# A change to a kernel

A Trainium2 kernel in Tile. Each change is traced through the code before it is run; then its result is given, and at the end why.

## The inputs

From the reference program:

~~~python
D_MODEL = 1024
BATCH = 1
SEQ = 512
DEPTH = 2
CTX_LEN = 256
GRID_W = 64
N_DIR = 2
MIX_W = 512
N_BRANCH = 3
HG_HEADS = 4
HG_DK = 128
HG_DV = MIX_W // HG_HEADS
ML_HEADS = 4
ML_DV = MIX_W // ML_HEADS
ML_DQK = ML_DV // 2
LRU_W = MIX_W
LRU_BLOCKS = 8
LRU_BD = LRU_W // LRU_BLOCKS
LRU_C = 8.0
CONV_W = 4
CONV_LEFT = 2
FFN_HIDDEN = ((8 * D_MODEL // 3 + 255) // 256) * 256
CHUNK = 64
EPS = 1e-6
NEG_BIG = -1e30
LB_TINY = 1e-30
IN_SIZES = (
    HG_HEADS * HG_DK,
    HG_HEADS * HG_DV,
    HG_HEADS * HG_DV,
    N_DIR * HG_HEADS * HG_DK,
    ML_HEADS * ML_DQK,
    ML_HEADS * ML_DQK,
    ML_HEADS * ML_DV,
    ML_HEADS * ML_DV,
    N_DIR * ML_HEADS,
    N_DIR * ML_HEADS,
    LRU_W,
    LRU_W,
    N_BRANCH * D_MODEL,
)
N_IN = sum(IN_SIZES)
ML_FGATE_IDX = 9
N_MIX_PARTS = 12
kernel_name = 'hybrid_hgrn2_mlstm_rglru_dit_trunk'
~~~

The reference program's inputs, by name, type and shape:

~~~text
x: float32 [1, 512, 1024]
c: float32 [1, 1024]
ctx: float32 [1, 256, 1024]
c_ctx: float32 [1024]
w_ada: float32 [2, 1024, 6144]
b_ada: float32 [2, 6144]
ln1: float32 [2, 1024]
w_in: float32 [2, 1024, 8208]
b_in: float32 [2, 8208]
hg_lb_raw: float32 [2, 2, 512]
hg_norm: float32 [2, 512]
ml_norm: float32 [2, 512]
conv_w: float32 [2, 4, 512]
conv_b: float32 [2, 512]
lru_gate_w: float32 [2, 2, 2, 8, 64, 64]
lru_gate_b: float32 [2, 2, 2, 512]
lru_lambda: float32 [2, 2, 512]
w_branch: float32 [2, 3, 512, 1024]
w_out: float32 [2, 1024, 1024]
ln2: float32 [2, 1024]
w_ffn_in: float32 [2, 1024, 5632]
w_ffn_out: float32 [2, 2816, 1024]
final_norm: float32 [1024]
~~~

## The kernel

This version passes the check below. Parts that the changes do not touch are left out, as marked.

~~~python
from contextlib import ExitStack
from itertools import chain
import concourse.bass as bass
import concourse.tile as tile
from concourse import mybir
from concourse._compat import with_exitstack
F32 = mybir.dt.float32
F32R = mybir.dt.float32r
I32 = mybir.dt.int32
U8 = mybir.dt.uint8
AF = mybir.ActivationFunctionType
OP = mybir.AluOpType
AX = mybir.AxisListType
D = 1024
NK = 8
CTX = 256
LAT = 512
T = CTX + LAT
NCH = 6
GW = 64
GR = 8
FFN = 2816
HID_PARTS = ((0, 8), (8, 8), (16, 6))
EPS = 1e-6
LRU_C = 8.0
GELU_C = 0.7978845608028654
O_Q, O_V, O_G, O_F = 0, 512, 1024, 1536
O_MQ, O_MK, O_MV, O_MO = 2560, 2816, 3072, 3584
O_IG, O_LX, O_LY, O_GATE = 4096, 4112, 4624, 5136
ORD = ((0, 1, 2, 3, 4, 5), (1, 0, 5, 4, 3, 2))
LEVELS = (1, 2, 4, 8, 16, 32, 64)
BUFS = {
    "q": 2, "F": 4, "K": 4, "Q": 4, "ks": 3, "kt": 2, "sd": 2, "o": 2, "th": 2, "z": 1, "v": 6,
    "bh": 8, "hid": 17, "gt": 3, "ny": 4, "tok": 6, "aw": 12, "jk": 1, "zs": 4, "adar": 2, "xn": 8,
}
M_ORDER = (("kt", T), ("sd", T), ("ks", 384), ("F", T), ("v", T), ("z", T), ("o", T), ("th", T), ("q", T), ("K", T), ("Q", T))
HOIST = 4000
@with_exitstack
def trunk_kernel(ctx: ExitStack, tc: tile.TileContext, a: dict, out: bass.AP):
    nc = tc.nc
    PSUM = bass.MemoryType.PSUM
    const = ctx.enter_context(tc.tile_pool(name="const", bufs=1))
    hp = ctx.enter_context(tc.tile_pool(name="hp", bufs=16))
    wp = ctx.enter_context(tc.tile_pool(name="wp", bufs=2))
    sm = ctx.enter_context(tc.tile_pool(name="sm", bufs=4))
    pp = ctx.enter_context(tc.tile_pool(name="pp", bufs=4, space=PSUM))
    dr = ctx.enter_context(tc.tile_pool(name="dr", bufs=1, space=bass.MemoryType.DRAM))
# ... lines 48 to 50 left out
    def nm(p):
        n_names[0] += 1
        return f"{part[0]}{p}{n_names[0]}"
    pool = [None]
    def S(tag, n=T, dt=F32, p=128):
        return pool[0].tile([p, n], dt, tag=tag, name=nm(tag), bufs=BUFS[tag])
    def phase(name, order=()):
        st = ExitStack()
        pool[0] = st.enter_context(tc.tile_pool(name=name, bufs=1, reuse_waits="tile"))
        for tag, n in order:
            S(tag, n)
        return st
    def H():
        return hp.tile([128, T], F32R, tag="h", name=nm("h"))
    def small(n, tag, p=128, dt=F32, bufs=4):
        return sm.tile([p, n], dt, tag=tag, name=nm(tag), bufs=bufs)
    def acc(dt=F32):
        return pp.tile([128, 512], dt, tag="acc", name=nm("acc"))
    def mx(dt=F32):
        return pp.tile([128, 512], dt, tag="mx", name=nm("mx"), bufs=2)
    def pl(dt=F32):
        return pp.tile([128, 512], dt, tag="pl", name=nm("pl"), bufs=2)
    def dram(shape):
        n = nm("d")
        return dr.tile(shape, F32, tag=n, name=n)
    def raw(ap, off, dims):
        return bass.AP(tensor=ap.tensor, offset=ap.offset + off, ap=[ap.ap[0]] + [list(d) for d in dims])
    V, ACT, G, PE = nc.vector, nc.scalar, nc.gpsimd, nc.tensor
    def ld(o, i):
        nc.sync.dma_start(o, i)
    ii = const.tile([128, 128], I32, name="ii")
    jj = const.tile([128, 128], I32, name="jj")
    G.iota(ii, pattern=[[0, 128]], base=0, channel_multiplier=1)
    G.iota(jj, pattern=[[1, 128]], base=0, channel_multiplier=0)
    ident = const.tile([128, 128], F32, name="ident")
    V.tensor_tensor(ident, ii, jj, op=OP.is_equal)
    ones = const.tile([128, 1], F32, name="ones")
    V.memset(ones, 1.0)
    crow = const.tile([16, 128], F32, name="crow")
    ld(crow[0:8], a["c"].rearrange("b (k p) -> (b k) p", p=128))
    ld(crow[8:16], a["c_ctx"].rearrange("(k p) -> k p", p=128))
    stp = phase("stp")
    tokst, awt = [], {}
    def tok_load(j0, j1):
        for j in range(j0, j1):
            t = S("tok", D)
            ld(t, a["ctx"][0, j * 128:(j + 1) * 128] if j < 2 else a["x"][0, (j - 2) * 128:(j - 1) * 128])
            tokst.append(t)
    def ada_src(l, s, j):
        return a["w_ada"][l][s * 256:(s + 1) * 256, j * 512:(j + 1) * 512].rearrange("(k p) c -> p k c", p=128)
    def aw_load(j):
        awt[j] = []
        for s in range(4):
            w = S("aw", 1024).rearrange("p (k c) -> p k c", k=2)
            ld(w, ada_src(0, s, j))
            awt[j].append(w)
    def rows(ap):
        return ap.rearrange("(r p) -> r p", p=128)
# ... lines 109 to 111 left out
    for l in range(2):
        specs = [
            [("b_ada", rows(a["b_ada"][l]), 48), ("ln1", rows(a["ln1"][l]), 8)],
            [("ln2", rows(a["ln2"][l]), 8), ("conv_w", a["conv_w"][l].rearrange("j (t p) -> (j t) p", p=128), 16),
             ("conv_b", rows(a["conv_b"][l]), 4),
             ("gate_b", a["lru_gate_b"][l].rearrange("d z (t p) -> (d z t) p", p=128), 16),
             ("lam", a["lru_lambda"][l].rearrange("d (t p) -> (d t) p", p=128), 8),
             ("hgn", rows(a["hg_norm"][l]), 4), ("mln", rows(a["ml_norm"][l]), 4)],
            [("b_lo", rows(a["b_in"][l, 0:4096]), 32), ("b_hi", rows(a["b_in"][l, 4112:8208]), 32)],
        ]
        if l == 0:
            specs[2] += [("lb", a["hg_lb_raw"].rearrange("l d (t p) -> (l d t) p", p=128), 16),
                         ("fn", rows(a["final_norm"]), 8)]
        for i, sp_ in enumerate(specs):
            n = sum(s[2] for s in sp_)
            vt_ = const.tile([128, n], F32, name=f"vec{l}{i}")
            vtiles.append((sp_, vt_, n))
            r = 0
            for name, src, k in sp_:
                vec[l][name] = vt_[:, r:r + k]
                r += k
    def vec_dma(i):
        sp_, vt_, n = vtiles[i]
        st = small(128, "vst", bufs=2)
        r = 0
        for name, src, k in sp_:
            ld(st[r:r + k], src)
            r += k
        return st
    def vec_load(i, st=None):
        _, vt_, n = vtiles[i]
        st = st or vec_dma(i)
        ps = pl()
        PE.transpose(ps[:, :n], st[:n], ident[:n, :n])
        V.tensor_copy(vt_, ps[:, :n])
    ps = pl()
    PE.transpose(ps[:, :16], crow, ident[:16, :16])
    csb = const.tile([128, 16], F32, name="csb")
    V.tensor_copy(csb, ps[:, :16])
    csg = const.tile([128, 16], F32, name="csg")
    ACT.activation(csg, csb, AF.Sigmoid)
    V.tensor_tensor(csg, csg, csb, op=OP.mult)
    csk = const.tile([128, 8, 2], F32, name="csk")
    V.tensor_copy(csk, csg.rearrange("p (s k) -> p k s", s=2))
    vst0 = vec_dma(0)
    aw_load(0)
    tok_load(0, 2)
    aw_load(2)
    tok_load(2, 6)
    aw_load(1)
    mod = [const.tile([128, 48, 2], F32, name=f"mod{l}") for l in range(2)]
    def split_w(w, n, wh, wl):
        ACT.activation(wh[:, :n], w[:, :n], AF.Copy)
        V.tensor_tensor(wl[:, :n], w[:, :n], wh[:, :n].bitcast(F32), op=OP.subtract)
    WN = 1088
    def wtiles():
        w = wp.tile([128, WN], F32, tag="w", name=nm("w"), bufs=2)
        wh = wp.tile([128, WN], F32R, tag="wh", name=nm("wh"), bufs=3)
        wl = wp.tile([128, WN], F32R, tag="wl", name=nm("wl"), bufs=3)
        return w, wh, wl
    def wload(src, r0, nk, c0, ncol, extra=None):
        with tc.high_priority(hoist[0]):
            w, wh, wl = wtiles()
            cw = ncol + (extra[1] if extra else 0)
            n = nk * cw
            v = w[:, :n].rearrange("p (k c) -> p k c", k=nk)
            ld(v[:, :, :ncol], src[r0:r0 + nk * 128, c0:c0 + ncol].rearrange("(k p) c -> p k c", p=128))
            if extra:
                ld(v[:, :, ncol:], src[r0:r0 + nk * 128, extra[0]:extra[0] + extra[1]].rearrange("(k p) c -> p k c", p=128))
            split_w(w, n, wh, wl)
        return (wh[:, :n].rearrange("p (k c) -> p k c", k=nk), wl[:, :n].rearrange("p (k c) -> p k c", k=nk))
    def ada_bias(l, j, p2):
        b = vec[l]["b_ada"][:, 4 * j:4 * j + 4]
        V.tensor_tensor(mod[l][:, 4 * j:4 * j + 4, :], p2, b[:, :, None].to_broadcast([128, 4, 2]), op=OP.add)
    def ada_pe(j):
        ps = pl()
        for s in range(4):
            w = awt[j][s]
            for k in range(2):
                kk = 2 * s + k
                PE.matmul(ps[0:2, :], csk[:, kk, :], w[:, k, :], start=kk == 0, stop=kk == 7)
        if j == 0:
            vec_load(0, vst0)
        with tc.high_priority(HOIST):
            rw = S("adar", 512, p=2)
            V.tensor_copy(rw, ps[0:2, :])
            p2 = pl()
            for i in range(4):
                PE.transpose(p2[:, 2 * i:2 * i + 2], rw[:, i * 128:(i + 1) * 128], ident[0:2, 0:2])
            ada_bias(0, j, p2[:, 0:8].rearrange("p (i s) -> p i s", s=2))
    def ada_acc(ac, kk, wv):
        for i in range(2):
            if kk == 0:
                V.tensor_scalar(ac[i], wv, csk[:, kk, i:i + 1], None, op0=OP.mult)
            else:
                V.scalar_tensor_tensor(ac[i], wv, csk[:, kk, i:i + 1], ac[i], op0=OP.mult, op1=OP.add)
    def ada_reduce(l, j, ac):
        p2 = mx()
        for i in range(4):
            for k in range(2):
                PE.matmul(p2[:, 2 * i + k:2 * i + k + 1], ac[k][:, i * 128:(i + 1) * 128], ones, start=True, stop=True)
        ada_bias(l, j, p2[:, 0:8].rearrange("p (i s) -> p i s", s=2))
    def ada_steps(l, js):
        for j in js:
            ac = None
            for s in range(4):
                was, part[0] = part[0], f"ada{l}_{j}_"
                w = wp.tile([128, WN], F32, tag="w", name=nm("w"), bufs=2)
                wv = w[:, :1024].rearrange("p (k c) -> p k c", k=2)
                with tc.high_priority(HOIST):
                    ld(wv, ada_src(l, s, j))
                if s == 0:
                    ac = [S("ny", 512), S("ny", 512)]
                for k in range(2):
                    ada_acc(ac, 2 * s + k, wv[:, k, :])
                if s == 3:
                    ada_reduce(l, j, ac)
                part[0] = was
                yield
    nsc = [[const.tile([128, 8, 2], F32, name=f"nsc{l}{i}") for i in range(2)] for l in range(2)]
    def norm_scale(l, i, m0, m1):
        part = (1, 4)[i]
        lnv = vec[l][("ln1", "ln2")[i]]
        V.scalar_tensor_tensor(nsc[l][i][:, m0:m1], mod[l][:, part * 8 + m0:part * 8 + m1, :], 1.0,
                               lnv[:, m0:m1, None].to_broadcast([128, m1 - m0, 2]), op0=OP.add, op1=OP.mult)
    def rsqrt(o, x, shape, scale, eps, tag):
        n = 1
        for k in shape:
            n *= k
        def small(_, tg, dt=F32):
            t = sm.tile([128, n], dt, tag=tg, name=nm(tg))
            return t.rearrange("p (h c) -> p h c", h=shape[0]) if len(shape) > 1 else t
        h = small(n, tag + "h")
        V.tensor_scalar(h, x, scale, eps, op0=OP.mult, op1=OP.add)
        ti = small(n, tag + "i", dt=I32)
        V.tensor_scalar(ti, h.bitcast(I32), 1, None, op0=OP.logical_shift_right)
        V.tensor_scalar(ti, ti, -1, 0x5F3759DF, op0=OP.mult, op1=OP.add)
        y = ti.bitcast(F32)
        for it in range(3):
            t = small(n, tag + "t")
            V.tensor_tensor(t, y, y, op=OP.mult)
            V.scalar_tensor_tensor(t, t, -0.5, h, op0=OP.mult, op1=OP.mult)
            y2 = o if it == 2 else small(n, tag + "y")
            V.scalar_tensor_tensor(y2, t, 1.5, y, op0=OP.add, op1=OP.mult)
            y = y2
    def log1p_exp_neg_abs(o, x, n, tag):
        e = small(n, tag + "e", bufs=1)
        ACT.activation(e, x, AF.Abs)
        ACT.activation(e, e, AF.Exp, scale=-1.0)
        t = small(n, tag + "u", bufs=1)
        V.tensor_scalar(t, e, 2.0, None, op0=OP.add)
        V.reciprocal(t, t)
        V.tensor_tensor(e, e, t, op=OP.mult)
        y2 = small(n, tag + "v", bufs=1)
        V.tensor_tensor(y2, e, e, op=OP.mult)
# ... lines 267 to 270 left out
        V.scalar_tensor_tensor(p, p, 1.0, e, op0=OP.add, op1=OP.mult)
        V.tensor_scalar(o, p, 2.0, None, op0=OP.mult)
    class Stat:
        def __init__(self, n):
            self.n, self.sq = n, None
        def add(self, x):
            t = S("ny", 512)[:, :self.n]
            ACT.activation(t, x, AF.Square)
            if self.sq is None:
                self.sq = t
            else:
                V.tensor_tensor(self.sq, self.sq, t, op=OP.add)
        def bcast(self):
            nch = self.n // 128
            ps = mx()
            for c in range(nch):
                PE.matmul(ps[:, c:c + 1], self.sq[:, c * 128:(c + 1) * 128], ones, start=True, stop=True)
            rs = small(nch, "nrs")
            rsqrt(rs, ps[:, :nch], (nch,), 1.0 / D, EPS, "nr")
            pb = mx()
            for c in range(nch):
                PE.transpose(pb[:, c * 128:(c + 1) * 128], rs[:, c:c + 1].to_broadcast([128, 128]), ident)
            return pb
    def norm_mod(l, i, xs, st, segs, hv):
        n = st.n
        pb = st.bcast()
        shift = (0, 3)[i]
        for m in range(NK):
            y = S("ny", 512)[:, :n]
            V.tensor_tensor(y, xs[m], pb[:, :n], op=OP.mult)
            for o0, o1, s, view in segs:
                hi, lo = hv(m, o0, o1)
                sc = nsc[l][i][:, m, s:s + 1]
                sh = mod[l][:, shift * 8 + m, s:s + 1]
                yv = y[:, o0:o1]
                if view:
                    yv = view(yv)
                ACT.activation(hi, yv, AF.Identity, scale=sc, bias=sh)
                ACT.activation(yv, yv, AF.Identity, scale=sc, bias=sh)
                V.tensor_tensor(lo, yv, hi.bitcast(F32), op=OP.subtract)
    def dense(w, ah, al, groups, nk=NK, ao=0):
        wh, wl = w
        for off, n in groups:
            ps = acc()
            i = 0
            for k in range(nk):
                for A, B in ((wh, ah), (wh, al), (wl, ah)):
                    PE.matmul(ps[:, :n], A[:, k, :], B[k][:, off - ao:off - ao + n], start=(i == 0), stop=(i == 3 * nk - 1))
                    i += 1
            yield ps[:, :n], off, n
    ALL = ((0, 512), (512, 256))
    HG3 = ((0, 384), (384, 384))
    LATG = ((256, 512),)
    xsp = [dram([128, T]) for m in range(NK)]
    hh = [H() for _ in range(NK)]
    hl = [H() for _ in range(NK)]
    part[0] = "st_"
    trs = small(6, "trs", bufs=1)
    tss = small(6, "tss", bufs=1)
    for g0, g1 in ((0, 2), (2, 6)):
        for c in range(g0, g1):
            junk = S("jk", D)
            ACT.activation(junk, tokst[c], AF.Square, accum_out=tss[:, c:c + 1])
        rsqrt(trs[:, g0:g1], tss[:, g0:g1], (g1 - g0,), 1.0 / D, EPS, "tr")
        for c in range(g0, g1):
            V.tensor_scalar(tokst[c], tokst[c], trs[:, c:c + 1], None, op0=OP.mult)
    ada_pe(0)
    aw_load(3)
    v0w = [wload(a["w_in"][0], kh * 512, 4, O_V, 256) for kh in range(2)]
    ada_pe(2)
    for m0 in (0, 4):
        if m0:
            ada_pe(1)
            ada_pe(3)
        with tc.high_priority(HOIST if m0 else 0):
            norm_scale(0, 0, m0, m0 + 4)
        tp = {}
        for c0, c1, s_ in ((0, 2, 1), (2, 6, 0)):
            n = (c1 - c0) * 128
            for m in range(m0, m0 + 4):
                if s_ and m % 2 == 0:
                    pc = mx()
                tp[m, s_] = pc[:, (m % 2) * 256:(m % 2 + 1) * 256] if s_ else acc()
                for c in range(c0, c1):
                    PE.transpose(tp[m, s_][:, (c - c0) * 128:(c - c0 + 1) * 128], tokst[c][:, m * 128:(m + 1) * 128], ident)
            for m in range(m0, m0 + 4):
                sl = slice(c0 * 128, c1 * 128)
                sc, sh = nsc[0][0][:, m, s_:s_ + 1], mod[0][:, m, s_:s_ + 1]
                ps = tp[m, s_]
                z = S("zs", 512)[:, :n]
                ACT.activation(hh[m][:, sl], ps[:, :n], AF.Identity, scale=sc, bias=sh)
                if s_ or m % 2:
                    ACT.activation(z, ps[:, :n], AF.Identity, scale=sc, bias=sh)
                else:
                    V.tensor_scalar(z, ps[:, :n], sc, sh, op0=OP.mult, op1=OP.add)
                V.tensor_tensor(hl[m][:, sl], z, hh[m][:, sl].bitcast(F32), op=OP.subtract)
    stp.close()
    mlmask = const.tile([128, 2, 128], F32, name="mlmask")
    V.tensor_tensor(mlmask[:, 0], ii, jj, op=OP.is_le)
    V.tensor_tensor(mlmask[:, 1], ii, jj, op=OP.is_ge)
    V.tensor_scalar(mlmask, mlmask, 1.0, 1e30, op0=OP.subtract, op1=OP.mult)
    xr = const.tile([128, 128], I32, name="xr")
    V.tensor_tensor(xr, ii, jj, op=OP.bitwise_xor)
    lmask = {}
    for c in LEVELS:
        lt = small(128, "lt", bufs=2)
        V.tensor_scalar(lt, xr, float(2 * c), None, op0=OP.is_lt)
        lmask[c] = const.tile([128, 128], U8, name=f"lm{c}")
        V.scalar_tensor_tensor(lmask[c], xr, float(c), lt, op0=OP.is_ge, op1=OP.mult)
    rst = const.tile([64, T], F32, name="rst")
    G.memset(rst, 1.0)
    G.memset(rst[0:32].rearrange("p (c t) -> p c t", t=128)[:, :, 0:1], 0.0)
    G.memset(rst[32:64].rearrange("p (c t) -> p c t", t=128)[:, :, 127:128], 0.0)
    Pm = [[const.tile([128, 3, 128], F32, name=f"P{i}{g}") for g in range(2)] for i in range(2)]
    for i in range(2):
        for g in range(2):
            G.memset(Pm[i][g], 0.0)
    for i in range(1, len(vtiles)):
        vec_load(i)
    lb = const.tile([128, 2, 8], F32, name="lb")
    oml = const.tile([128, 2, 8], F32, name="oml")
    lbm = const.tile([128, 2, 8], F32, name="lbm")
    lr = vec[0]["lb"].rearrange("p (l d) -> p l d", l=2)
    lmx = small(8, "lbmx", bufs=1)
    V.tensor_tensor(lmx, lr[:, 0], lr[:, 1], op=OP.max)
    le = small(16, "lbe", bufs=1).rearrange("p (l d) -> p l d", l=2)
    V.tensor_tensor(le, lr, lmx[:, None, :].to_broadcast([128, 2, 8]), op=OP.subtract)
    ACT.activation(le, le, AF.Exp)
    lsum = small(8, "lbs", bufs=1)
    V.tensor_tensor(lsum, le[:, 0], le[:, 1], op=OP.add)
    V.reciprocal(lsum, lsum)
    V.tensor_tensor(le, le, lsum[:, None, :].to_broadcast([128, 2, 8]), op=OP.mult)
    V.tensor_tensor(lb[:, 0], le[:, 0], le[:, 0], op=OP.subtract)
    V.tensor_tensor(lb[:, 1], le[:, 0], le[:, 1], op=OP.add)
    V.tensor_tensor(lb[:, 1], lb[:, 1], le[:, 0], op=OP.subtract)
    V.tensor_scalar(oml, lb, -1.0, 1.0, op0=OP.mult, op1=OP.add)
    V.tensor_scalar(lbm, lb, 1e-30, None, op0=OP.max)
    sp8, nsp8 = [], []
    for l in range(2):
        nb = const.tile([128, 32], F32, name=f"negb{l}")
        V.tensor_scalar(nb, vec[l]["b_lo"], -1.0, None, op0=OP.mult)
        negb[l] = nb
        hb = const.tile([128, 64], F32, name=f"halfb{l}")
# ... lines 414 to 420 left out
        V.tensor_scalar(nl, nl, 0.0, None, op0=OP.max)
        s8 = const.tile([128, 8], F32, name=f"sp8{l}")
        V.tensor_tensor(s8, nl, l1, op=OP.add)
        V.tensor_scalar(s8, s8, LRU_C, None, op0=OP.mult)
        n8 = const.tile([128, 8], F32, name=f"nsp8{l}")
        V.tensor_scalar(n8, s8, -1.0, None, op0=OP.mult)
        sp8.append(s8)
        nsp8.append(n8)
    def bcol(l, c0):
        if c0 < 4096:
            return vec[l]["b_lo"][:, c0 // 128:c0 // 128 + 1]
        i = (c0 - 4112) // 128
        return vec[l]["b_hi"][:, i:i + 1]
    def nbcol(l, c0):
        return negb[l][:, c0 // 128:c0 // 128 + 1]
    def hbcol(l, c0):
        i = c0 // 128 if c0 < 4096 else 32 + (c0 - 4112) // 128
        return halfb[l][:, i:i + 1]
    qs = (nc.sync, nc.scalar)
    def layer(l, hh, hl):
        out_ch = range(NCH) if l == 0 else range(2, NCH)
        t0 = 0 if l == 0 else 256
        OG = ALL if l == 0 else LATG
        OT = slice(t0, T)
        no = T - t0
        c0_, nco = out_ch[0], len(out_ch)
        w_in = a["w_in"][l]
        def proj(c0, groups):
            w = wload(w_in, 0, NK, c0, 128)
            yield from dense(w, hh, hl, groups)
        def proj_tok(c0, ncol, extra, cb, ws=None):
            if ws is None:
                ws = [wload(w_in, kh * 512, 4, c0, ncol, extra) for kh in range(2)]
            n = ncol + (extra[1] if extra else 0)
            for c in range(NCH):
                ps = acc()
                i = 0
                for k in range(NK):
                    wh, wl = ws[k // 4]
                    for A, B in ((hh, wh), (hl, wh), (hh, wl)):
                        PE.matmul(ps[:, :n], A[k][:, c * 128:(c + 1) * 128], B[:, k % 4, :], start=(i == 0),
                                  stop=(i == 23))
                        i += 1
# ... lines 464 to 471 left out
        def v_half(hf):
            part[0] = f"L{l}v{hf}_"
            def cb(c, ps):
                V.tensor_tensor(vt[hf][c // 3][:, c % 3, :], ps[:, :256], vb[:, hf * 256:(hf + 1) * 256], op=OP.add)
            proj_tok(O_V + hf * 256, 256, None, cb, v0w if l == 0 and hf == 0 else None)
        def vhg(c, h):
            return vt[h // 2][c // 3][:, c % 3, (h % 2) * 128:(h % 2 + 1) * 128]
        za = [dram([128, T]) for _ in range(4)]
        zb = [dram([128, T]) for _ in range(4)]
        zc = [dram([128, T]) for _ in range(4)]
        def head_norm_out(os_, nw, gts, zs, tagp):
            k = len(os_)
            red = small(k * 6, tagp + "red", bufs=2).rearrange("p (h c) -> p h c", h=k)
# ... lines 485 to 492 left out
            for i, o in enumerate(os_):
# ... lines 494 to 496 left out
                for off, n in OG:
                    ps = mx()
                    for c in range(off // 128, (off + n) // 128):
                        PE.transpose(ps[:, c * 128 - off:(c + 1) * 128 - off], o[:, c * 128:(c + 1) * 128], ident)
                    V.scalar_tensor_tensor(z[:, off:off + n], ps[:, :n], nw(i), gts[i][:, off:off + n], op0=OP.mult, op1=OP.mult)
                ld(zs[i][:, OT], z[:, OT])
        def hgrn(h):
            part[0] = f"L{l}hg{h}_"
            P = Pm[h % 2]
            q = S("q")
            gt = S("th")
            def silu_proj(dst, col):
                for ps, off, n in proj(col, OG):
                    sl = dst[:, off:off + n]
                    ACT.activation(sl, ps, AF.Sigmoid, bias=bcol(l, col))
                    V.scalar_tensor_tensor(sl, ps, bcol(l, col), sl, op0=OP.add, op1=OP.mult)
            silu_proj(q, O_Q + h * 128)
            F = [S("F").rearrange("p (d t) -> p d t", d=2) for g in range(2)]
            K = [S("K").rearrange("p (d t) -> p d t", d=2) for g in range(2)]
            for d in range(2):
                col = O_F + d * 512 + h * 128
                om, lm = oml[:, l, d * 4 + h:d * 4 + h + 1], lbm[:, l, d * 4 + h:d * 4 + h + 1]
                for ps, off, n in proj(col, HG3):
                    g = off // 384
                    ACT.activation(F[g][:, 1 - d], ps, AF.Sigmoid, bias=bcol(l, col))
                    ACT.activation(K[g][:, d], ps, AF.Sigmoid, bias=nbcol(l, col), scale=-1.0)
                    V.tensor_scalar(F[g][:, 1 - d], F[g][:, 1 - d], om, lm, op0=OP.mult, op1=OP.add)
                    V.tensor_scalar(K[g][:, d], K[g][:, d], om, None, op0=OP.mult)
# ... lines 525 to 529 left out
            Q = []
            dps = pl()
            for g in range(2):
                a0, a1 = rng[g]
                s_, e_ = a0 * 128, a1 * 128
                ks = S("ks", 384)
                V.tensor_tensor(ks[:, s_:e_], K[g][:, 0, s_:e_], K[g][:, 1, s_:e_], op=OP.add)
                V.tensor_tensor(ks[:, s_:e_], ks[:, s_:e_], q[:, g * 384 + s_:g * 384 + e_], op=OP.mult)
                for c in range(a0, a1):
                    PE.matmul(dps[:, 3 * g + c:3 * g + c + 1], ks[:, c * 128:(c + 1) * 128], ones, start=True, stop=True)
                Qg = S("Q").rearrange("p (d t) -> p d t", d=2)
                V.tensor_tensor(Qg[:, :, s_:e_], F[g][:, :, s_:e_],
                                q[:, None, g * 384 + s_:g * 384 + e_].to_broadcast([128, 2, e_ - s_]), op=OP.mult)
                Q.append(Qg)
            dcol = small(6, "dcol", bufs=2)
            V.tensor_copy(dcol[:, c0_:], dps[:, c0_:NCH])
            nb = 384
            def comp(X, c, a0, a1):
                n = (a1 - a0) * 128
                dims = [[2 * c, n // (2 * c)], [384 + c, 2]] + ([[1, c]] if c > 1 else [])
                return raw(X[:, 0, 0:1], a0 * 128, dims)
            for c in LEVELS:
                for g in range(2):
# ... lines 553 to 556 left out
                    ACT.activation(raw(ks[:, 0:1], a0 * 128, dims), comp(K[g], c, a0, a1), AF.Copy)
                    pv = pl()
                    for j in range(a0, a1):
                        PE.matmul(pv[:, j * 128:(j + 1) * 128], ks[:, j * 128:(j + 1) * 128], comp(Q[g], c, j, j + 1),
                                  start=True, stop=True)
                    V.copy_predicated(P[g][:, a0:a1], lmask[c][:, None, :].to_broadcast([128, a1 - a0, 128]),
# ... lines 563 to 573 left out
            for d in range(2):
                kt = S("kt").rearrange("p (c k) -> p c k", c=NCH)
                need = sorted(ORD[d][:-1])
                for g in range(2):
                    cs = [c for c in need if c // 3 == g]
                    ps = mx()
                    for c in cs:
                        PE.transpose(ps[:, (c - 3 * g) * 128:(c - 3 * g + 1) * 128],
                                     K[g][:, d, (c - 3 * g) * 128:(c - 3 * g + 1) * 128], ident)
                    runs = []
                    for c in cs:
                        if runs and runs[-1][1] == c:
                            runs[-1][1] = c + 1
                        else:
# ... lines 588 to 592 left out
                for i0 in (0, 4):
                    ups = mx()
                    for i in range(i0, min(i0 + 4, 5)):
                        c = ORD[d][i]
                        us[i] = ups[:, (i - i0) * 128:(i - i0 + 1) * 128]
                        PE.matmul(us[i], kt[:, c], vhg(c, h), start=True, stop=True)
                for i in range(5):
                    c = ORD[d][i]
# ... lines 601 to 607 left out
            for g in range(2):
                a0, a1 = rng[g]
                ps = mx()
                for j in range(a0, a1):
                    c = 3 * g + j
                    po = ps[:, j * 128:(j + 1) * 128]
                    prev = [(d, ORD[d].index(c) - 1) for d in range(2) if ORD[d].index(c) > 0]
                    PE.matmul(po, P[g][:, j], vhg(c, h), start=True, stop=not prev)
                    for i, (d, ix) in enumerate(prev):
                        PE.matmul(po, Q[g][:, 1 - d, j * 128:(j + 1) * 128], st[d][:, ix], start=False, stop=i == len(prev) - 1)
                for j in range(a0, a1):
                    c = 3 * g + j
# ... lines 620 to 622 left out
        for hf in range(2):
            v_half(hf)
            hgrn(2 * hf)
            hoist[0] = HOIST
            hgrn(2 * hf + 1)
        gw = a["lru_gate_w"][l]
        def lru(i):
            part[0] = f"L{l}lru{i}_"
            x = S("q")
            for ps, off, n in proj(O_LX + i * 128, ALL):
                ACT.activation(x[:, off:off + n], ps, AF.Identity, bias=bcol(l, O_LX + i * 128))
            xc = S("F")
            cw = lambda j: vec[l]["conv_w"][:, j * 4 + i:j * 4 + i + 1]
# ... lines 636 to 646 left out
            for d in range(2):
                s_r, s_i = S("K"), S("K")
                for z, dst in ((0, s_r), (1, s_i)):
                    bi = (d * 2 + z) * 4 + i
                    for off, n in ALL:
                        ps = pl()
                        PE.matmul(ps[:, :n], wg[:, 2 * d + z], xc[:, off:off + n], start=True, stop=True)
                        ACT.activation(dst[:, off:off + n], ps[:, :n], AF.Sigmoid, bias=vec[l]["gate_b"][:, bi:bi + 1])
                av = S("Q")
                ACT.activation(av, s_r, AF.Exp, scale=nsp8[l][:, d * 4 + i:d * 4 + i + 1])
                ACT.activation(s_r, s_r, AF.Tanh, scale=sp8[l][:, d * 4 + i:d * 4 + i + 1])
                a2 = S("kt")
                V.tensor_tensor(a2, av, av, op=OP.mult)
# ... lines 660 to 672 left out
            for ps, off, n in proj(O_LY + i * 128, OG):
                ACT.activation(y[:, off:off + n], ps, AF.Identity, bias=bcol(l, O_LY + i * 128))
            ACT.activation(t2[:, OT], y[:, OT], AF.Square)
            V.tensor_scalar(t2[:, OT], t2[:, OT], 0.044715, 1.0, op0=OP.mult, op1=OP.add)
            V.tensor_tensor(t2[:, OT], t2[:, OT], y[:, OT], op=OP.mult)
            ACT.activation(th[:, OT], t2[:, OT], AF.Tanh, scale=GELU_C)
            V.scalar_tensor_tensor(y[:, OT], th[:, OT], 1.0, y[:, OT], op0=OP.add, op1=OP.mult)
            V.tensor_tensor(hs[0][:, OT], hs[0][:, OT], hs[1][:, OT], op=OP.add)
# ... lines 681 to 692 left out
            def cb(c, ps, hf=hf):
                V.tensor_tensor(mv[c][:, 2 * hf:2 * hf + 2, 0:128], ps[:, :256].rearrange("p (h v) -> p h v", h=2),
                                vbm[:, hf * 256:(hf + 1) * 256].rearrange("p (h v) -> p h v", h=2), op=OP.add)
                if hf == 1:
                    V.tensor_tensor(Gi[:, c].rearrange("p (d x) -> p d x", d=2)[:, :, 0:4],
                                    ps[:, 256:264].rearrange("p (d x) -> p d x", d=2),
                                    vbm[:, 512:520].rearrange("p (d x) -> p d x", d=2), op=OP.add)
                    V.tensor_tensor(fpre[:, c * 8:c * 8 + 8], ps[:, 264:272], vbm[:, 520:528], op=OP.add)
# ... lines 701 to 705 left out
        V.tensor_scalar(fpre, fpre, 0.0, None, op0=OP.min)
        V.tensor_tensor(Gf.rearrange("p c (d x) -> p (c d) x", d=2)[:, :, 0:4],
                        fpre.rearrange("p (c x) -> p c x", x=4), l1.rearrange("p (c x) -> p c x", x=4), op=OP.subtract)
        Ri, Rf = S("K", p=64), S("K", p=64)
        for Gx, R in ((Gi, Ri), (Gf, Rf)):
            for g in range(2):
                ps = mx()
                for c in range(3):
                    PE.transpose(ps[0:64, c * 128:(c + 1) * 128], Gx[:, 3 * g + c], ident)
                ACT.activation(R[:, g * 384:(g + 1) * 384], ps[0:64, :384], AF.Copy)
        m_, b_ = S("K", p=64), S("K", p=64)
# ... lines 717 to 727 left out
        V.tensor_copy(mp[32:64, 2:5], mch[32:64, 3:6, 0])
        V.tensor_tensor(Ri, Ri, b_, op=OP.subtract)
        V.tensor_tensor(b_, b_, m_, op=OP.subtract)
        uch = b_.rearrange("p (c t) -> p c t", t=128)
        ul = small(6, "ul", p=64, bufs=1)
# ... lines 733 to 744 left out
        ACT.activation(Rf, Rf, AF.Exp)
        ACT.activation(m_, m_, AF.Exp, scale=-1.0)
        colt = []
        for nm_, R in (("cC", Ri), ("cW", Rf), ("cE", m_)):
            ct = small(NCH * 64, nm_, bufs=1)
            ps = mx()
            for c in range(NCH):
                PE.transpose(ps[:, c * 64:(c + 1) * 64], R[:, c * 128:(c + 1) * 128], ident[:64, :64])
            V.tensor_copy(ct, ps[:, :384])
            colt.append(ct.rearrange("p (c r) -> p c r", c=NCH))
        cC, cW, cE = colt
        def mlstm(p):
# ... lines 757 to 760 left out
            for ps, off, n in proj(O_MK + p * 128, ALL):
                ACT.activation(kp[:, off:off + n], ps, AF.Identity, bias=bcol(l, O_MK + p * 128))
            ths = [S("th"), S("th")]
            for i in range(2):
                col = O_MO + (2 * p + i) * 128
                for ps, off, n in proj(col, OG):
                    ACT.activation(ths[i][:, off:off + n], ps, AF.Tanh, scale=0.5, bias=hbcol(l, col))
                V.tensor_scalar(ths[i][:, OT], ths[i][:, OT], 0.5, 0.5, op0=OP.mult, op1=OP.add)
            kt = S("kt")
            for g in range(2):
                ps = mx()
                for c in range(3):
                    PE.transpose(ps[:, c * 128:(c + 1) * 128], kp[:, (3 * g + c) * 128:(3 * g + c + 1) * 128], ident)
                ACT.activation(kt[:, g * 384:(g + 1) * 384], ps[:, :384], AF.Copy)
            wb, cst = [], []
# ... lines 776 to 781 left out
            for d in range(2):
# ... lines 783 to 791 left out
                for i0 in (0, 3):
                    ups = mx()
                    for i in range(i0, min(i0 + 3, 5)):
                        c = ORD[d][i]
                        us[i] = ups[:, (i - i0) * 129:(i - i0 + 1) * 129]
                        for b in range(2):
                            PE.matmul(us[i][64 * b:64 * b + 64], kw[:, c * 128 + 64 * b:c * 128 + 64 * b + 64], mv[c][:, 2 * p + b, :],
                                      start=True, stop=True)
                for i in range(5):
# ... lines 801 to 808 left out
            for c in out_ch:
# ... lines 810 to 820 left out
                for b in range(2):
                    ps = pl()
                    PE.matmul(ps[:, 0:128], kp[64 * b:64 * b + 64, c * 128:(c + 1) * 128],
                              qp[64 * b:64 * b + 64, c * 128:(c + 1) * 128], start=True, stop=True)
                    pu, uu = [t[:, :512].rearrange("p (d h t) -> p d h t", d=2, h=2)[:, :, b, :] for t in (pt, ub)]
                    V.tensor_tensor(pu, ps[:, None, 0:128].to_broadcast([128, 2, 128]), uu, op=OP.mult)
                for b in range(2):
                    po = mx()
                    for d in range(2):
                        ix = ORD[d].index(c) - 1
                        pv = po[:, d * 129:(d + 1) * 129]
                        k = 2 * d + b
                        PE.matmul(pv, pt[:, k * 128:(k + 1) * 128], mv[c][:, 2 * p + b, :], start=True, stop=ix < 0)
                        if ix >= 0:
                            PE.matmul(pv, wb[d][64 * b:64 * b + 64, c * 128:(c + 1) * 128],
                                      cst[d][64 * b:64 * b + 64, ix, :], start=False, stop=True)
                    rd = small(2, "mrd", bufs=4)
# ... lines 838 to 840 left out
                    o = hsl[b][:, c * 128:(c + 1) * 128]
                    ACT.activation(o, po[:, 0:128], AF.Identity, scale=rd[:, 0:1])
                    V.scalar_tensor_tensor(o, po[:, 129:257], rd[:, 1:2], o, op0=OP.mult, op1=OP.add)
            head_norm_out(hsl, lambda i: vec[l]["mln"][:, 2 * p + i:2 * p + i + 1], ths, zb[2 * p:2 * p + 2], "mn")
# ... lines 845 to 848 left out
        XO = t0
        def B(tag, dt=F32):
            return S(tag, no, dt)
        def gate(br, m, gt):
            col = O_GATE + br * D + m * 128
            for ps, off, n in proj(col, OG):
                ACT.activation(gt[:, off - XO:off - XO + n], ps, AF.Tanh, scale=0.5, bias=hbcol(l, col))
            return gt
        filler = iter(())
# ... lines 858 to 861 left out
        mh, mlo = [], []
        for n_, (br, zs) in enumerate(((0, za), (2, zc), (1, zb))):
            part[0] = f"L{l}br{br}_"
            bh, bl = [], []
            for i in range(4):
                z = B("gt")
                ld(z, zs[i][:, OT])
                zh, zl = B("bh", F32R), B("bh", F32R)
                ACT.activation(zh, z, AF.Copy)
                V.tensor_tensor(zl, z, zh.bitcast(F32), op=OP.subtract)
                bh.append(zh)
                bl.append(zl)
            gts = [gate(br, m, B("gt")) for m in range(2)] if n_ else []
            for m in range(NK):
                w = wload(a["w_branch"][l, br], 0, 4, m * 128, 128)
                gt = gts.pop(0) if n_ else mg[m]
                for ps, off, n in dense(w, bh, bl, OG, nk=4, ao=XO):
                    sl = slice(off - XO, off - XO + n)
                    V.scalar_tensor_tensor(gt[:, sl], gt[:, sl], 1.0, ps, op0=OP.add, op1=OP.mult)
                    if n_:
                        V.tensor_tensor(mg[m][:, sl], mg[m][:, sl], gt[:, sl], op=OP.add)
                if n_ == 2:
                    h_, l_ = B("hid", F32R), B("hid", F32R)
                    ACT.activation(h_, mg[m], AF.Copy, scale=0.5)
                    V.scalar_tensor_tensor(l_, mg[m], 0.5, h_.bitcast(F32), op0=OP.mult, op1=OP.subtract)
                    mh.append(h_)
                    mlo.append(l_)
                    mg[m] = None
                next(filler, None)
                if n_ and m + 2 < NK:
                    gts.append(gate(br, m + 2, B("gt")))
        for _ in filler:
            pass
        part[0] = f"L{l}out_"
        GA = (0, 512) if l == 0 else (256, 256)
        GB = (512, 256)
        xs = []
        for m in range(NK):
            x = B("bh")
            if l == 0:
# ... lines 902 to 904 left out
                for g in range(2):
                    ps = pl()
                    for c in range(3):
                        PE.transpose(ps[:, c * 128:(c + 1) * 128], tk[:, 3 * g + c], ident)
                    ACT.activation(x[:, g * 384:(g + 1) * 384], ps[:, :384], AF.Copy)
            else:
# ... lines 911 to 915 left out
        def segs(off, n):
            return [(o, e, 1 if o < CTX else 0) for o, e in ((off, min(off + n, CTX)), (max(off, CTX), off + n)) if o < e]
        def resid(m, part, ps, off, n):
            for o, e, s_ in segs(off, n):
                xv = xn[m][:, o - XO:e - XO]
                V.scalar_tensor_tensor(xv, ps[:, o - off:e - off], mod[l][:, part * 8 + m, s_:s_ + 1], xv, op0=OP.mult, op1=OP.add)
        if l == 0:
            norm_scale(0, 1, 0, 8)
        for off, n in (GA, GB):
            st = Stat(n)
            for m in range(NK):
                w = wload(a["w_out"][l], 0, NK, m * 128, 128)
                for ps, _, _ in dense(w, mh, mlo, ((off, n),), ao=XO):
                    if l == 0:
                        resid(m, 2, ps, off, n)
                    else:
                        c_ = (off - 256) // GR
                        xv = xs[m].rearrange("p (r c) -> p c r", c=GW)[:, c_:c_ + n // GR, :]
                        V.scalar_tensor_tensor(xn[m][:, off - 256:off - 256 + n].rearrange("p (c r) -> p c r", r=GR),
                                               ps.rearrange("p (c r) -> p c r", r=GR), mod[l][:, 16 + m, 0:1], xv, op0=OP.mult, op1=OP.add)
                st.add(xn[m][:, off - XO:off - XO + n])
            norm_mod(l, 1, [x[:, off - XO:off - XO + n] for x in xn], st, [(o - off, e - off, s_, None) for o, e, s_ in segs(off, n)],
                     lambda m, o, e: (h2h[m][:, off + o:off + e], h2l[m][:, off + o:off + e]))
        w_fi, w_fo = a["w_ffn_in"][l], a["w_ffn_out"][l]
# ... lines 940 to 942 left out
        def ffn_in(j, up, w, groups):
# ... lines 944 to 948 left out
            for ps, off, n in dense(w, h2h, h2l, groups):
                sl = slice(off - XO, off - XO + n)
                if not up:
                    ACT.activation(gt[:, sl], ps, AF.Sigmoid)
                    V.tensor_tensor(gt[:, sl], gt[:, sl], ps, op=OP.mult)
                else:
                    V.tensor_tensor(gt[:, sl], gt[:, sl], ps, op=OP.mult)
                    ACT.activation(zh[:, sl], gt[:, sl], AF.Copy)
                    V.tensor_tensor(zl[:, sl], gt[:, sl], zh[:, sl].bitcast(F32), op=OP.subtract)
        def wffn(j, up):
            return wload(w_fi, 0, NK, up * FFN + j * 128, 128)
        for pi, (j0, nj) in enumerate(HID_PARTS):
            part[0] = f"L{l}ffn{pi}_"
            units = [(j, up) for j in range(j0, j0 + nj) for up in range(2)]
            if pi == 0:
                ws = [wffn(*u) for u in units[:3]]
                for g in (GA, GB):
                    for u, w in zip(units[:3], ws):
                        if g is GB and not u[1]:
                            gt = hid[u[0]][0]
                            for ps, off, n in dense(w, h2h, h2l, (g,)):
                                sl = slice(off - XO, off - XO + n)
                                ACT.activation(gt[:, sl], ps, AF.Sigmoid)
                                V.tensor_tensor(gt[:, sl], gt[:, sl], ps, op=OP.mult)
                        else:
                            ffn_in(*u, w, (g,))
# ... lines 975 to 986 left out
        for _ in filler:
            pass
        if l == 0:
            norm_scale(1, 0, 0, 8)
            norm_scale(1, 1, 0, 8)
            nh, nl = [H() for _ in range(NK)], [H() for _ in range(NK)]
# ... lines 993 to 1013 left out
                def hv(m, o, e):
                    if off + o < CTX:
                        return nh[m][:, off + o:off + e], nl[m][:, off + o:off + e]
                    r0, r1 = (off + o - CTX) // GW, (off + e - CTX) // GW
                    return [t[m][:, CTX:T].rearrange("p (c r) -> p r c", r=GR)[:, r0:r1, :] for t in (nh, nl)]
# ... lines 1019 to 1043 left out
_INS = ['x', 'c', 'ctx', 'c_ctx', 'w_ada', 'b_ada', 'ln1', 'w_in', 'b_in', 'hg_lb_raw', 'hg_norm', 'ml_norm',
        'conv_w', 'conv_b', 'lru_gate_w', 'lru_gate_b', 'lru_lambda', 'w_branch', 'w_out', 'ln2',
        'w_ffn_in', 'w_ffn_out', 'final_norm']
_OUTS = [((1, 512, 1024), 'float32')]
def kernel(**inputs):
# ... lines 1049 to 1055 left out
    for name in _INS:
        v = _np.ascontiguousarray(inputs[name])
        arrays[f"in_{name}_dram"] = v
        args[name] = nc.dram_tensor(f"in_{name}_dram", v.shape, _mybir.dt.from_np(v.dtype), kind="ExternalInput").ap()
    outs = []
    for i, (shape, dtype) in enumerate(_OUTS):
        dt = _mybir.dt.from_np(_np.dtype(dtype))
        outs.append(nc.dram_tensor(f"out_{i}_dram", shape, dt, kind="ExternalOutput").ap())
# ... lines 1064 to 1068 left out
~~~

## The check

Each version is built for the chip and then run in the instruction-level simulator with its race detector on. The run must end, and the outputs must be finite and agree with the reference within bounds. A version can fail by a data race, a semaphore race, a deadlock, NaN or inf, wrong values, a read of memory that it has not written, or a refusal by the build. The simulator fills memory that was never written with NaN and refuses most reads of bytes that still belong to an earlier tile. Tile gives a tile its slot at its first write; tiles of one tag take their slots in the order in which the code first writes them, while other ready work may be reordered; a deadlock over slots is found when the kernel is built.

## Change 1, to the kernel above

~~~diff
--- before.py
+++ after.py
@@ -155,10 +155,10 @@
     V.tensor_copy(csk, csg.rearrange("p (s k) -> p k s", s=2))
     vst0 = vec_dma(0)
     aw_load(0)
+    aw_load(2)
     tok_load(0, 2)
-    aw_load(2)
+    aw_load(1)
     tok_load(2, 6)
-    aw_load(1)
     mod = [const.tile([128, 48, 2], F32, name=f"mod{l}") for l in range(2)]
     def split_w(w, n, wh, wl):
         ACT.activation(wh[:, :n], w[:, :n], AF.Copy)
@@ -190,8 +190,6 @@
             for k in range(2):
                 kk = 2 * s + k
                 PE.matmul(ps[0:2, :], csk[:, kk, :], w[:, k, :], start=kk == 0, stop=kk == 7)
-        if j == 0:
-            vec_load(0, vst0)
         with tc.high_priority(HOIST):
             rw = S("adar", 512, p=2)
             V.tensor_copy(rw, ps[0:2, :])
@@ -206,7 +204,7 @@
             else:
                 V.scalar_tensor_tensor(ac[i], wv, csk[:, kk, i:i + 1], ac[i], op0=OP.mult, op1=OP.add)
     def ada_reduce(l, j, ac):
-        p2 = mx()
+        p2 = pl()
         for i in range(4):
             for k in range(2):
                 PE.matmul(p2[:, 2 * i + k:2 * i + k + 1], ac[k][:, i * 128:(i + 1) * 128], ones, start=True, stop=True)
@@ -327,43 +325,57 @@
     part[0] = "st_"
     trs = small(6, "trs", bufs=1)
     tss = small(6, "tss", bufs=1)
-    for g0, g1 in ((0, 2), (2, 6)):
+    GRP = ((0, 2, 1), (2, 6, 0))
+    tp = {}
+    def st_norm(g):
+        g0, g1, _ = GRP[g]
         for c in range(g0, g1):
             junk = S("jk", D)
             ACT.activation(junk, tokst[c], AF.Square, accum_out=tss[:, c:c + 1])
         rsqrt(trs[:, g0:g1], tss[:, g0:g1], (g1 - g0,), 1.0 / D, EPS, "tr")
         for c in range(g0, g1):
             V.tensor_scalar(tokst[c], tokst[c], trs[:, c:c + 1], None, op0=OP.mult)
+    def st_transpose(g, m0):
+        c0, c1, _ = GRP[g]
+        for m in range(m0, m0 + 4):
+            if g == 0 and m % 2 == 0:
+                pc = mx()
+            tp[m, g] = acc() if g else pc[:, (m % 2) * 256:(m % 2 + 1) * 256]
+            for c in range(c0, c1):
+                PE.transpose(tp[m, g][:, (c - c0) * 128:(c - c0 + 1) * 128], tokst[c][:, m * 128:(m + 1) * 128], ident)
+    def st_mod(g, m0):
+        c0, c1, s_ = GRP[g]
+        n = (c1 - c0) * 128
+        for m in range(m0, m0 + 4):
+            sl = slice(c0 * 128, c1 * 128)
+            sc, sh = nsc[0][0][:, m, s_:s_ + 1], mod[0][:, m, s_:s_ + 1]
+            ps = tp[m, g]
+            z = S("zs", 512)[:, :n]
+            ACT.activation(hh[m][:, sl], ps[:, :n], AF.Identity, scale=sc, bias=sh)
+            if m % 2:
+                ACT.activation(z, ps[:, :n], AF.Identity, scale=sc, bias=sh)
+            else:
+                V.tensor_scalar(z, ps[:, :n], sc, sh, op0=OP.mult, op1=OP.add)
+            V.tensor_tensor(hl[m][:, sl], z, hh[m][:, sl].bitcast(F32), op=OP.subtract)
+    vec_load(0, vst0)
     ada_pe(0)
     aw_load(3)
+    st_norm(0)
+    ada_pe(2)
+    norm_scale(0, 0, 0, 4)
+    st_transpose(0, 0)
+    st_mod(0, 0)
+    ada_pe(1)
+    st_norm(1)
+    st_transpose(1, 0)
+    st_mod(1, 0)
+    ada_pe(3)
+    norm_scale(0, 0, 4, 8)
     v0w = [wload(a["w_in"][0], kh * 512, 4, O_V, 256) for kh in range(2)]
-    ada_pe(2)
-    for m0 in (0, 4):
-        if m0:
-            ada_pe(1)
-            ada_pe(3)
-        with tc.high_priority(HOIST if m0 else 0):
-            norm_scale(0, 0, m0, m0 + 4)
-        tp = {}
-        for c0, c1, s_ in ((0, 2, 1), (2, 6, 0)):
-            n = (c1 - c0) * 128
-            for m in range(m0, m0 + 4):
-                if s_ and m % 2 == 0:
-                    pc = mx()
-                tp[m, s_] = pc[:, (m % 2) * 256:(m % 2 + 1) * 256] if s_ else acc()
-                for c in range(c0, c1):
-                    PE.transpose(tp[m, s_][:, (c - c0) * 128:(c - c0 + 1) * 128], tokst[c][:, m * 128:(m + 1) * 128], ident)
-            for m in range(m0, m0 + 4):
-                sl = slice(c0 * 128, c1 * 128)
-                sc, sh = nsc[0][0][:, m, s_:s_ + 1], mod[0][:, m, s_:s_ + 1]
-                ps = tp[m, s_]
-                z = S("zs", 512)[:, :n]
-                ACT.activation(hh[m][:, sl], ps[:, :n], AF.Identity, scale=sc, bias=sh)
-                if s_ or m % 2:
-                    ACT.activation(z, ps[:, :n], AF.Identity, scale=sc, bias=sh)
-                else:
-                    V.tensor_scalar(z, ps[:, :n], sc, sh, op0=OP.mult, op1=OP.add)
-                V.tensor_tensor(hl[m][:, sl], z, hh[m][:, sl].bitcast(F32), op=OP.subtract)
+    for g in range(2):
+        st_transpose(g, 4)
+        with tc.high_priority(HOIST if g == 0 else 0):
+            st_mod(g, 4)
     stp.close()
     mlmask = const.tile([128, 2, 128], F32, name="mlmask")
     V.tensor_tensor(mlmask[:, 0], ii, jj, op=OP.is_le)
~~~

### Trace

1. The diff, hunk by hunk.
 - Load order becomes aw 0, aw 2, tok 0-1, aw 1, tok 2-5 (tags `aw`, `tok`).
 - `ada_pe` loses `vec_load(0, vst0)` (tag `pl`, const tile `vec00`).
 - `ada_reduce` takes `p2` from `pl()` instead of `mx()`.
 - The start block becomes `st_norm`, `st_transpose`, `st_mod` with `tp` keyed `(m, g)`. It touches `jk`, `trs`, `tss`, `mx`, `acc`, `zs`, `hh`, `hl`.
 - `vec_load(0, vst0)` moves ahead of `ada_pe(0)`, and the `v0w` loads move behind `ada_pe(3)`.
 - For the context group, even `m` now forms `z` with `V.tensor_scalar`. `norm_scale` loses its hoist, while `st_mod(0, 4)` gains one.

2. Tag `aw`, 12 slots. Loads 0, 2 and 1 first-write 4+4+4 = 12 tiles, so none waits. `aw_load(3)` first-writes tiles 13 to 16 and needs the first four tiles of the tag, those of `awt[0]`. Their only readers are the 8 matmuls of `ada_pe(0)`, traced before `aw_load(3)`. Do these matmuls wait on anything behind those DMAs? They need `csk`, `awt[0]` and a `pl` slot, all earlier. The indexing is by `awt[j]`, so the changed order cannot hand slab 2 to `ada_pe(1)`. This place closes.

3. Tag `tok`, 6 slots for 6 tiles, appended in order 0,1 then 2..5. `tokst[c]` therefore still means chunk c.

4. Does anything read `b_ada` or `ln1` before it is written? `vst0 = vec_dma(0)` writes 48+8 = 56 rows of the `vst` tile. `vec_load` transposes `st[:n]` with `ident[:56, :56]` and copies 56 columns to `vt_`. This now stands before `ada_pe(0)`, whose `ada_bias` reads `b_ada` columns 0..3, and before `norm_scale`, which reads `ln1`. The removed call also preceded its readers, and the new one precedes more of them. Exactly one call remains for index 0, since the later loop starts at 1.

5. Tag `pl`, 2 slots, order of first writes: crow transpose, vec_load(0), ps(j=0), p2(0), ps(2), p2(2), ps(1), p2(1), ps(3), p2(3). ps(0) needs the crow tile's slot, freed by the copy to `csb`. p2(0) needs the vec_load tile, freed by the copy to `vt_`. ps(2) needs ps(0), freed by the copy to `rw`. p2(2) needs p2(0), freed by `ada_bias`. Each release depends only on instructions traced before the claim. The hoisted transposes of p2(j) precede the matmuls of the next ps in the code as well, so the hoist creates no inversion. `adar` has 2 slots and each `rw` dies at its four transposes.

6. Which `mod` columns are ready? `ada_pe(j)` writes columns 4j..4j+3. `norm_scale(0,0,0,4)` reads part 1, columns 8..11, which is j=2, done just before. `st_mod(0,0)` and `st_mod(1,0)` read the shift in columns 0..3, which is j=0. `norm_scale(0,0,4,8)` reads columns 12..15 (j=3), and `st_mod(g,4)` reads shift columns 4..7 (j=1). `ada_pe(1)` and `ada_pe(3)` are both traced before. `nsc` columns 0..3 and 4..7 are each written before use. All values are those of the old order.

7. `st_norm`. g=0: chunks 0 and 1 write `tss[:, 0:1]` and `tss[:, 1:2]`; `rsqrt` with shape (2,) reads `tss[:, 0:2]`, writes `trs[:, 0:2]`; the tokens are scaled in place. g=1: chunks 2..5, shape (4,). Nothing reads an unwritten column. `st_norm(0)` precedes `st_transpose(0,0)` and `st_norm(1)` precedes `st_transpose(1,0)`, so no raw token is transposed.

8. `st_transpose` in Python. Is `pc` unbound? For g=0, m0=0 the trip m=0 makes `pc`, m=1 uses columns 256..511, m=2 makes the next, m=3 its half; m0=4 also starts even. For g=1 the conditional takes `acc()` and never evaluates `pc`. Each piece is 2·128 = 256 columns inside its half, or 4·128 = 512 in a whole bank.

9. PSUM slots. g=0 takes two `mx` tiles per call, with 2 slots; `st_mod(0,0)` reads them before `st_transpose(0,4)` claims again, and `ada_pe` uses no `mx` in between. g=1 takes four `acc` tiles with 4 slots, read by `st_mod(1,0)` before `st_transpose(1,4)`. Every set is fully transposed before its mods, and never exceeds its slots. Tags total 4+2+2 = 8 banks, unchanged.

10. The new VectorE read of a context bank: for m=0, `ACT.activation(hh...)` and `V.tensor_scalar(z...)` read columns 0..255 of `pc`, while for m=1 ACT reads columns 256..511. The Trainium skill's PSUM page says that even two readers of one bank and quadrant collide. Are they ordered? All are slices of one Tile tile, and Tile serializes two-engine pairs in one bank of a tensor. Transposes into the other half are also in that tensor. The operand is one PSUM input with two [128,1] fp32 SBUF scalars and an SBUF output, which is legal for VectorE. The arithmetic `x*sc+sh` is the same as the activation's up to rounding, and `hl` takes the difference to `hh`.

11. Group mapping: `GRP[0]` = (0,2,1) gives columns 0..255 and scale index 1, while `GRP[1]` = (2,6,0) gives 256..767 and index 0. Together `hh` and `hl` are filled for m 0..7 over all 768 columns, each once. The 16 `h` tiles have 16 slots.

12. Can the hoisted `st_mod(0,4)` jam `zs` (4 slots)? Its z tiles come after the eight of `st_mod(0,0)` and `st_mod(1,0)` in code order, so their first writes also come after. Those eight are freed by subtractions that depend on `acc`, `mx`, `nsc` and `mod` written earlier. No release depends on a hoisted instruction. The unhoisted `norm_scale(0,0,4,8)` only delays the hoisted readers through its data dependency.

13. `v0w`: two wloads of 4·256 = 1024 columns, below 1088, using 2 of 2 `w`, 2 of 3 `wh`, 2 of 3 `wl`. The split frees `w`. The tiles live until `v_half(0)`, as they must, and nothing else claims these tags in the moved span.

14. `ada_reduce` on `pl`: eight single-column matmuls, each start and stop, then `ada_bias` reads columns 0..7. A start clears written-bits, not data, so finished columns stay. Could both `pl` slots be held by unfinished users when the filler runs? The printed `next(filler, None)` stands between branch tiles, where `dense` uses `acc` and no `pl` tile is open. The lines that build the filler and the later ffn calls are left out; the printed `pl` users there open and drain theirs locally.

15. Weighing. No fault is certain or shown possible. The riskiest new access is VectorE's read of the shared `pc` bank beside ScalarE; it closes because both halves are slices of one tile whose bank accesses Tile orders. The next riskiest is the hoisted `st_mod(0, 4)`, closed by the code order of `zs`. Moved reads all follow their writers. The forecast is a pass.

Verdict before the run: it passes the check (chance of passing: 91 in 100).

### Result

The version passed the check.

## Why change 1 passed

A near version read memory that it had not written, or went out of bounds:

~~~text
RuntimeError: Attempt to read data for sbuf tensor vec00_86 (id: 11) accessed memory that's uninitialized
~~~

From that version to this one:

~~~diff
--- before.py
+++ after.py
@@ -358,7 +358,7 @@
                 V.tensor_scalar(z, ps[:, :n], sc, sh, op0=OP.mult, op1=OP.add)
             V.tensor_tensor(hl[m][:, sl], z, hh[m][:, sl].bitcast(F32), op=OP.subtract)
+    vec_load(0, vst0)
     ada_pe(0)
     aw_load(3)
-    vec_load(0, vst0)
     st_norm(0)
     ada_pe(2)
~~~

The easiest break is the first read of `vec00`. `ada_pe(0)` ends in `ada_bias(0, j, ...)`, which reads `vec[l]["b_ada"][:, 4 * j:4 * j + 4]`, a slice of that const tile. Only the `V.tensor_copy(vt_, ps[:, :n])` in `vec_load(0, vst0)` writes it. Before the change the call sat inside `ada_pe` under `if j == 0:`, ahead of `ada_bias`. The change removes it there, so its place in the start block decides. Here `vec_load(0, vst0)` stands directly before `ada_pe(0)`.

The near version has it after `aw_load(3)`, so `ada_bias` for j = 0 is traced before any write of the tile. The simulator then reports a read of `vec00_86` as uninitialized. The message names the tensor but not the reader; `ada_bias` is the likely one, as `norm_scale`, the reader of `ln1`, comes later than both positions. The rule comes from the code and the message: Tile orders a read after writes traced before it and cannot supply a write traced later.

The other moves hold too: `norm_scale(0, 0, 0, 4)` follows `ada_pe(2)`, `norm_scale(0, 0, 4, 8)` follows `ada_pe(3)`, and each `st_norm` precedes its transposes.

The trace in hindsight. The forecast was right. Step 4 decided it: it asked who writes `b_ada` and `ln1` and found the call before `ada_bias`. One phrase there is false: "the new one precedes more of them". The removed call already preceded every reader of `vec00`, the `ada_bias` of j = 0 being the first, so the new place precedes the same readers and no more. Step 12 says that no release depends on a hoisted instruction; that holds of the hoisted `st_mod(0, 4)` alone, since the earlier `z` tiles read `mod`, which the hoisted `ada_bias` calls write, and these are traced before their readers. The counts of 12 `aw` tiles, 56 rows, 8 banks and 1024 columns recount correctly. Step 14 rested partly on the left-out filler lines; the pass settles that doubt for the build and the simulator. The bank sharing between VectorE and ScalarE in step 10 raised no error in the simulator; on a chip it is not run.

To carry over. When a helper loses a call that filled a constant tile and the call is placed elsewhere, find the first reader inside the functions called nearby, here `ada_bias` within `ada_pe(0)`, and check that the write is traced before it.
